# A change to a kernel

A Trainium2 kernel in raw Bass. Each change is traced through the code before it is run; then its result is given, and at the end why.

## The inputs

From the reference program:

~~~python
D_MODEL = 1024
BATCH = 1
SEQ = 256
DEPTH = 2
MOBA_HEADS = 8
HEAD_DIM = 64
MOBA_BLOCK = 256
MOBA_TOPK = 3
MOBA_Q_CHUNK = 16
MLA_HEADS = 8
MLA_Q_LORA = 384
MLA_KV_LORA = 256
MLA_NOPE = 64
MLA_ROPE = 32
MLA_V = 64
ROPE_THETA = 10000.0
DIFF_HEADS = 4
DIFF_QK = 64
DIFF_V = 2 * DIFF_QK
PLE_DIM = 256
Q_BLOCK = 128
NORM_EPS = 1e-5
NEG = -1e30
MOBA_W = MOBA_HEADS * HEAD_DIM
MLA_W = MLA_HEADS * MLA_V
DIFF_W = DIFF_HEADS * DIFF_V
DIFF_QK_W = DIFF_HEADS * 2 * DIFF_QK
IN_SIZES = (MOBA_W, MOBA_W, MOBA_W, MOBA_W,
            MLA_Q_LORA, MLA_KV_LORA, MLA_ROPE, MLA_W,
            DIFF_QK_W, DIFF_QK_W, DIFF_W, DIFF_W)
IN_WIDTH = sum(IN_SIZES)
N_BRANCH = 3
ALPHA = (2 * DEPTH) ** 0.25
BETA = (8 * DEPTH) ** -0.25
D_MIX = D_MODEL
GROUP_DIM = 64
W_A = D_MIX // 4
W_SSD = D_MIX // 2
W_CONF = D_MIX - W_A - W_SSD
A_CONV = 3
SSD_HEAD_DIM = 64
SSD_HEADS = W_SSD // SSD_HEAD_DIM
SSD_GROUPS = 2
SSD_STATE = 128
SSD_CONV = 4
SSD_CHUNK = 128
CONF_KERNEL = 31
def setup_inputs(seed=0):
    out = dict(first_inputs(seed))
    for name, value in second_inputs(seed + 1).items():
        if name != "x":
            out[name + "_2"] = value
    return out
def setup_inputs(seed=0):
    import zlib
    import numpy as np
    out = dict(_drawn_inputs(seed))
    spreads = {}
    factors = {'mla_q_norm_g': 8.0,
     'mla_kv_norm_g': 8.0,
     'diff_lambda': 2.862,
     'diff_subln_g': 8.0,
     'b_merge': 8.0,
     'conf_ln_g_2': 4.339,
     'conf_ln_b_2': 5.741,
     'norm_final_2': 8.107,
     'conv_ssd_b_2': 3.349,
     'ssd_norm_w_2': 3.432,
     'norm_ffn_2': 2.703}
    for name, (base, spread) in spreads.items():
        noise = np.random.default_rng([zlib.crc32(name.encode()), seed]).standard_normal(out[name].shape)
        drawn = base * np.exp(spread * noise) if base else spread * noise
        out[name] = __import__('jax').numpy.asarray(drawn.astype(out[name].dtype))
    for name, factor in factors.items():
        out[name] = (out[name] * factor).astype(out[name].dtype)
    return out
~~~

## The kernel

This version passes the check below. Parts that the changes do not touch are left out, as marked.

~~~python
from contextlib import ExitStack
import numpy as np
import concourse.bass as bass
from concourse import mybir
F32 = mybir.dt.float32
ACT = mybir.ActivationFunctionType
ALU = mybir.AluOpType
AX = mybir.AxisListType
P = 128
S = 256
TT = S // P
D = 1024
DT = D // P
LAYERS = 2
HEADS = 8
HD = 64
ROPE = 32
MLA_D = HD + ROPE
# ... lines 19 to 21 left out
FF = 2816
# ... lines 23 to 26 left out
RING = 3
RING_E = 6
SPLITS_E = 3
UNITS_E = 42
SLOT = 2048
# ... lines 32 to 64 left out
    half = ROPE // 2
# ... lines 66 to 84 left out
    def at(self, turn, n):
        return turn * self.per + n
class Groups:
    def __init__(self, table, full, drained_a, drained_v, banks=BANKS):
# ... lines 89 to 92 left out
        self.full, self.drained = full, {"a": drained_a, "v": drained_v}
    def index(self, name):
        return self.names.index(name)
    def nth(self, g):
        return sum(o == self.owner[g] for o in self.owner[:g + 1])
    def count(self, owner):
        return sum(o == owner for o in self.owner)
    def wait_full(self, eng, turn, name):
        eng.wait_ge(self.full.h, self.full.at(turn, self.index(name) + 1))
        return self.index(name) % self.banks
# ... lines 103 to 111 left out
BATCHES = [("moba", 0), ("moba", 1), ("diff", 0), ("diff", 1), ("mla", 0), ("mla", 1)]
# ... lines 113 to 125 left out
    x for c, br in ((1, "b"), (2, "c"))
# ... lines 127 to 129 left out
STEPS = ("A", "B", "V")
# ... lines 131 to 143 left out
TAKEN1 = [list(range(len(UNITS1[0]))), [1, 2, 0] + list(range(3, len(UNITS1[1])))]
# ... lines 145 to 153 stand in the diff
SPLIT_AT = [[u for u, kind in enumerate(kinds) if kind == "split"] for kinds in KINDS1]
ORDER2 = ([("ms", "a"), ("gg", "a"), ("gv", "v"), ("xb0", "a"), ("xb1", "a"), ("dt", "v"), ("xb2", "a"), ("xb3", "a"),
           ("ac", "a"), ("ax", "v"), ("acs", "a")]
          + [(f"acb{j}", "a") for j in range(4)]
# ... lines 158 to 165 stand in the diff
    ctx = ExitStack()
    with ctx:
        def sb(name, shape, stack=ctx):
            return stack.enter_context(nc.sbuf_tensor(name, shape, F32))
        def sb_r(name, shape, stack=ctx):
            return stack.enter_context(nc.sbuf_tensor(name, shape, mybir.dt.float32r))
        def sem(name):
            return ctx.enter_context(nc.semaphore(name))
        def signal(name, per=0):
            return Signal(sem(name), per)
        bank = [ctx.enter_context(nc.psum_tensor(f"bank{i}", [P, 512], F32)) for i in range(8)]
        m0 = ExitStack()
        ring = sb("ring", [P, RING, SLOT], m0)
        whi = sb_r("weights_high", [P, 2, SLOT], m0)
        wlo = sb_r("weights_low", [P, 2, SLOT], m0)
# ... lines 181 to 184 left out
        m0 = ExitStack()
        xh = sb_r("x_high", [P, DT, S], m0)
# ... lines 187 to 190 left out
        zeros = ctx.enter_context(nc.sbuf_tensor("zeros", [P, 512], mybir.dt.bfloat16))
# ... lines 192 to 199 stand in the diff
        kr = sb("kr", [P, S], m1)
        qb = sb("qb", [P, HEADS, S], m1)
# ... lines 202 to 210 stand in the diff
# ... lines 211 to 220 left out
        cn, merged = cq, dqk
        r1, ou = qb, kb
# ... lines 223 to 229 left out
        bc = q2[:, Q_BC:Q_BC + 16]
        hf = sb("hf", [P, 2, 2, S], m2)
        ta = sb("ta", [P, 2, 2, S], m2)
        tb = sb("tb", [P, 2, 2, S], m2)
# ... lines 234 to 249 left out
# ... lines 250 to 255 stand in the diff
        xth = sb("xth", [P, 8, S], m3)
        yt = sb("yt", [P, 2, S], m3)
        hh = sb_r("h_high", [P, DT, S], m3)
        hl = sb_r("h_low", [P, DT, S], m3)
# ... lines 260 to 274 left out
        landed = [signal(f"w_landed{i}", 16 * N_UNITS1 // RING) for i in range(RING)]
        landed_e = [signal(f"expert_w_landed{i}") for i in range(RING_E)]
        w_free = signal("w_slot_free", PLAIN1)
        eh_done, el_done, e_used = (signal(n, UNITS_E) for n in (
            "expert_w_high_done", "expert_w_low_done", "expert_unit_used"))
        hi_done, lo_done = (signal(n, 2 * len(SPLIT1)) for n in ("w_high_done", "w_low_done"))
        used = signal("split_half_used", len(SPLIT1))
        xh_ready, xl_ready = signal("x_high_ready", 4), signal("x_low_ready", 4)
        h_part, hh_ready, hl_ready = (signal(n, 4) for n in ("h_tiles_ready", "h_high_ready", "h_low_ready"))
        first_units = N_UNITS1 * LAYERS
        def split_unit(layer, q):
            if q < len(SPLIT1):
                return layer * N_UNITS1 + SPLIT_AT[layer][q]
            if layer + 1 < LAYERS:
                return (layer + 1) * N_UNITS1 + SPLIT_AT[layer + 1][q - len(SPLIT1)]
            return first_units + split_at2[q - len(SPLIT1)]
# ... lines 291 to 297 left out
        full = signal("group_full", sum(n not in STEPS for n, _ in ORDER1))
        dr_a = signal("drained_by_scalar", sum(o == "a" for _, o in ORDER1))
        dr_v = signal("drained_by_vector", sum(o == "v" for _, o in ORDER1))
        G1 = Groups([x for x in ORDER1 if x[0] not in STEPS], full, dr_a, dr_v)
# ... lines 302 to 308 left out
        gated = signal("branch_gated", 3)
        dt_neg, dt_w = signal("dt_neg_abs", 1), signal("dt_exp_plus_1", 1)
        lamp, lame = signal("lambda_sums", 1), signal("lambda_exp", 1)
# ... lines 312 to 317 stand in the diff
# ... lines 318 to 320 left out
        def unit_view(slot, cols, k):
            return ring[:, slot, 0:k * cols].rearrange("p (k n) -> p k n", n=cols)
# ... lines 323 to 326 left out
        def views(b, n=2):
            return bank[b][:, :].rearrange("p (t s) -> p t s", t=n)
        units2 = []
        FD = FF // S
        FF_FIRST, FF_LOOP = 3, (FD - 3) // 2
        for i in range(LAYERS):
# ... lines 333 to 336 left out
            if i == 0:
                assert FD % 2 == 1
                for steps, downs in [((0, 1), (0,)), ((2,), (1, 2))] + [((j, j + 1),) * 2 for j in range(3, FD, 2)]:
                    for j in steps:
                        units2 += [("ffn_w_gate_2", 0, j * S, 256, 8), ("ffn_w_up_2", 0, j * S, 256, 8)]
                    units2 += [("ffn_w_down_2", 0, j * S, 1024, 2) for j in downs]
# ... lines 343 to 361 stand in the diff
                return a[name][layer, c0:c0 + k * P, :].rearrange("(k p) n -> p k n", p=P)
            return a[name][layer, 0:k * P, c0:c0 + cols].rearrange("(k p) n -> p k n", p=P)
# ... lines 364 to 371 left out
        def unit_used(eng, turn, m, s=0):
            eng.wait_ge(e_used.h, turn * UNITS_E + s * 6 + (m + 1))
        @block.sync
        def _(sp):
            sp.dma_start(cst[:, 0:P], a["cst"][:, 0:P]).then_inc(ident_in, 16)
            sp.dma_start(y[:, 0:DT, :].rearrange("p (t a) s -> p t (a s)", t=TT),
# ... lines 378 to 385 stand in the diff
                    sp.dma_start(unit_view(u % RING, cols, k), dram.rearrange("(k p) n -> p k n", p=P)).then_inc(
                        landed[u % RING].h, 16)
# ... lines 388 to 395 stand in the diff
# ... lines 396 to 458 left out
# ... lines 459 to 466 stand in the diff
# ... lines 467 to 477 left out
        def _(pe):
            owed = [None]
            def mm(dst, w, x, start, stop, share=False):
                ins = pe.matmul(dst, w, x, start=start, stop=stop, skip_group_check=share)
                if owed[0]:
                    ins.then_inc(owed[0].h, 1)
                    owed[0] = None
                return ins
            def split_project(b, slot, lo_at, x, count):
                wh, wl = (w[:, slot, :].rearrange("p (k n) -> p k n", n=S) for w in (whi, wlo))
                for t in range(2):
                    pe.wait_ge(lo_done.h, lo_at + t)
                    cols = slice(t * P, (t + 1) * P)
                    for kk in range(DT):
                        mm(views(b)[:, t, :], wh[:, kk, cols], x[0][:, kk, :], kk == 0, False)
                        mm(views(b)[:, t, :], wh[:, kk, cols], x[1][:, kk, :], False, False)
                        ins = mm(views(b)[:, t, :], wl[:, kk, cols], x[0][:, kk, :], False, kk == DT - 1)
                    ins.then_inc((used if t == 0 else count).h, 1)
            def split_project_first(b, slot, lo_at, x, count, wait_high, wait_low):
# ... lines 497 to 505 left out
                for kk in range(DT):
                    if kk % 2 == 0:
                        wait_low(kk // 2)
                    for t in range(2):
                        ins = mm(views(b)[:, t, :], wh[:, kk, t * P:(t + 1) * P], x[1][:, kk, :], False,
# ... lines 511 to 516 stand in the diff
                for t in range(TT):
                    rows = slice(t * P, (t + 1) * P)
# ... lines 519 to 537 left out
            def layer_body(layer):
                unit, splits = [0], [0]
                def turn_to(kind):
                    at = unit[0]
                    unit[0] += 1
                    u, before = TAKEN1[layer][at], TAKEN1[layer][at - 1]
# ... lines 544 to 546 left out
                def take(cols, k):
                    u = turn_to("plain")
# ... lines 549 to 560 stand in the diff
                        G1.wait_drained(pe, layer - 1, [n for i, n in enumerate(G1.names) if i % BANKS == g][-1])
                    return G1.wait_bank(pe, layer, name)
                def project(name, w, x, k, m=P, wait_x=None):
                    b = begin(name)
                    for t in range(2):
                        for kk in range(k):
                            if wait_x and t == 0 and kk % 2 == 0:
                                wait_x(kk // 2)
                            ins = mm(views(b)[0:m, t, :], w[:, kk, t * m:(t + 1) * m], x[:, kk, :],
                                     kk == 0, kk == k - 1)
                    ins.then_inc(full.h, 1)
# ... lines 572 to 630 left out
                for name, who in ORDER1:
# ... lines 632 to 704 left out
                    elif name[:2] == "dn":
# ... lines 706 to 708 left out
                        b = begin(name)
                        mm(bank[b][:, :], ONES[P], gates[:, 2 * j:2 * j + 2, :], True, True).then_inc(full.h, 1)
# ... lines 711 to 729 stand in the diff
                                pe.wait_ge(ready.h, ready.at(layer, kk // 2 + 1))
                            ins = mm(views(b)[:, 0, :], ONES[D], src[:, kk, :], kk == 0, kk == DT - 1)
                        ins.then_inc(full.h, 1)
# ... lines 733 to 744 left out
            def owed_by(u):
                return w_free if u and kinds2[u - 1] == "plain" else None
# ... lines 747 to 752 left out
            def take(cols, k):
                u = turn_to("plain")
                unit_wait(pe, first_units + u)
                return unit_view(u % RING, cols, k)
            def take_split(count):
                turn_to("split")
                q = splits[0]
                splits[0] += 1
                return q % 2, 2 * (first_splits + q) + 1, (hh, hl), count
# ... lines 762 to 765 left out
                def begin(name):
                    return G2.wait_bank(pe, m, name)
# ... lines 768 to 889 left out
            def norm(n):
# ... lines 891 to 896 left out
                ins.then_inc(nrm["full"].h, 1)
                if n < 3:
# ... lines 899 to 910 stand in the diff
# ... lines 911 to 913 left out
            split_project_first(0, *take_split(ff_full), *wait_h(1))
# ... lines 915 to 942 stand in the diff
# ... lines 943 to 1094 left out
        def _(act):
            def fn(dst, src, func, **kw):
# ... lines 1097 to 1108 stand in the diff
                def free(t):
                    if q >= 2:
                        turn, before = layer, SPLIT1[q - 2]
                    elif layer:
# ... lines 1113 to 1123 stand in the diff
            def drain_ple(layer, j):
# ... lines 1125 to 1138 left out
            def layer_body(layer):
# ... lines 1140 to 1159 left out
                def after(name, halves=(0, 1)):
                    split1(layer, SPLIT1.index(name) + 2, halves)
                def gate_tanh(name, k):
                    b = G1.wait_full(act, layer, name)
# ... lines 1164 to 1171 stand in the diff
                        G1.wait_drained(act, layer, f"b{'abc'[j // 4 - 1]}{j % 4}")
                    for t in range(2):
# ... lines 1174 to 1181 stand in the diff
                drain(layer, "aq0", aqk[:, 0:2, :], scale)
# ... lines 1183 to 1245 left out
                for n in range(2):
# ... lines 1247 to 1252 stand in the diff
# ... lines 1253 to 1263 left out
# ... lines 1264 to 1284 stand in the diff
                    else:
                        G1.wait_drained(act, layer, "lm")
                    fn(sq[:, 2 * j:2 * j + 2, :], r1[:, 2 * j:2 * j + 2, :], ACT.Square).then_inc(ln_sq.h, 1)
# ... lines 1288 to 1313 left out
            def split2(i, free, times=0, halves=(0, 1)):
# ... lines 1315 to 1321 stand in the diff
                        act.wait_ge(used.h, first_splits + i - 1)
# ... lines 1323 to 1325 left out
            def high_ffn(g, halves=(0, 1)):
# ... lines 1327 to 1334 stand in the diff
                        G2.wait_full(act, 0, SPLIT2[len(SPLIT2) + g - 2])
                split2(len(SPLIT2) + g, free, halves=halves)
# ... lines 1337 to 1436 left out
            def gate(step, half, b):
                act.wait_ge(ff_full.h, step)
                fn(ta[:, half], views(b), ACT.Tanh, scale=0.5).then_inc(ff_t.h, 1)
# ... lines 1440 to 1442 left out
            high_ffn(4)
# ... lines 1444 to 1463 stand in the diff
# ... lines 1464 to 1539 left out
        def _(dve):
            link_at = [0, 0]
            def tt_(dst, x, z, op):
                return nc.vector.tensor_tensor(dst, x, z, op)
# ... lines 1544 to 1547 left out
            def stt(dst, x, s1, z, op0, op1):
                return nc.vector.scalar_tensor_tensor(out=dst, in0=x, scalar=s1, in1=z, op0=op0, op1=op1)
# ... lines 1550 to 1554 left out
            def layer_body(layer):
# ... lines 1556 to 1591 left out
# ... lines 1592 to 1597 stand in the diff
                    tt_(xl[:, pair, :], xT[:, pair, :], xh[:, pair, :].bitcast(F32), ALU.subtract).then_inc(
# ... lines 1599 to 1649 left out
                gate(0)
# ... lines 1651 to 1656 stand in the diff
# ... lines 1657 to 1659 left out
# ... lines 1660 to 1665 stand in the diff
                        g = gates[:, 2 * j:2 * j + 2, :]
                        G1.wait_drained(dve, layer, f"mg{4 * c + j}")
                        dst = merged[:, 2 * j:2 * j + 2, :]
# ... lines 1669 to 1672 left out
                        stt(u, g, 1.0, views(b), ALU.add, ALU.mult).then_inc(dr_v.h, 1)
                        G1.wait_drained(dve, layer, f"b{br}{j}")
# ... lines 1675 to 1684 stand in the diff
                    link(stt(u, u, 1.0, pleT[:, 2 * j:2 * j + 2, :], ALU.add, ALU.mult))
                    stt(merged[:, 2 * j:2 * j + 2, :], u, 0.5, r1[:, 2 * j:2 * j + 2, :], ALU.mult, ALU.add).then_inc(
                        r2_ready.h, 1)
                b = G1.wait_full(dve, layer, "lm")
                for j in range(4):
                    pair = slice(2 * j, 2 * j + 2)
# ... lines 1691 to 1703 left out
            def low2(i, t):
                n = first_units + split_at2[i]
                dve.wait_ge(hi_done.h, 2 * (first_splits + i) + t + 1)
                tt_(half_of(wlo[:, i % 2, :], t), half_of(ring[:, n % RING, :], t),
                    half_of(whi[:, i % 2, :], t).bitcast(F32), ALU.subtract).then_inc(lo_done.h, 1)
            def mixer(m):
                def drain(name):
# ... lines 1711 to 1717 stand in the diff
# ... lines 1718 to 1784 left out
                def state_out(j):
                    b = drain(f"ys{j}")
                    for t in range(2):
                        k = 2 * j + t
# ... lines 1789 to 1795 stand in the diff
                G2.wait_drained(dve, m, "gg")
                stt(gp[:, :, CONF_TAPS - 1:], ta[:, 0], 1.0, views(b), ALU.add, ALU.mult).then_inc(d2v.h, 1)
# ... lines 1798 to 1910 left out
            def gate_up(step, half, b):
                dve.wait_ge(ff_t.h, step)
# ... lines 1913 to 1919 stand in the diff
            with dve.Fori(0, FF_LOOP) as jj:
# ... lines 1921 to 1929 left out
            def low(turn, m, s=0):
                dve.wait_ge(eh_done.h, turn * UNITS_E + s * 6 + (m + 1))
                tt_(ewl[:, m % SPLITS_E, :], ring_e[:, slot_e(m), :], ewh[:, m % SPLITS_E, :].bitcast(F32),
                    ALU.subtract).then_inc(el_done.h, 1)
# ... lines 1934 to 2084 left out
        def _(pool):
# ... lines 2086 to 2090 left out
            nc.gpsimd.memset(ones[:, 3], 1.0 / P).then_inc(ones_set, 1)
# ... lines 2092 to 2105 stand in the diff
                pool.dma_start(par[:, :], a["params1"][layer, :, :]).then_inc(par_in.h, 16)
                for q in range(1, len(SPLIT1) + (1 if layer + 1 < LAYERS else 2)):
                    low1(layer, q)
            def low2(i, times=0):
                n = first_units + split_at2[i]
                low(n % RING, i % 2, times + (2 * (first_splits + i) + 1))
            for m in range(LAYERS):
# ... lines 2113 to 2124 left out
                        ins = nc.gpsimd.tensor_scalar(diag[:, k, t, :], ident, q2[:, c:c + 1], None, ALU.mult)
# ... lines 2126 to 2136 stand in the diff
# ... lines 2137 to 2166 left out
~~~

## The check

Each version is built for the chip and then run in the instruction-level simulator with its race detector on. The run must end, and the outputs must be finite and agree with the reference within bounds. A version can fail by a data race, a semaphore race, a deadlock, NaN or inf, wrong values, a read of memory that it has not written, or a refusal by the build. The simulator fills memory that was never written with NaN and refuses most reads of bytes that still belong to an earlier tile.

## Change 1, to the kernel above

~~~diff
--- before.py
+++ after.py
@@ -145,9 +145,12 @@
 N_UNITS1 = len(UNITS1[0])
 assert N_UNITS1 % RING == 0
 SPLIT1 = ([f"{h}{x}{n}" for h in "ad" for x in "qkv" for n in range(2)] + ["mc0", "mc1"]
-          + [f"{z}z{n}" for z in "abc" for n in range(2)] + [f"mg{j}" for j in range(12)])
+          + [f"{z}z{n}" for z in "abc" for n in range(2)]
+          + [x for c, br in enumerate("abc") for x in [f"mg{4 * c + j}" for j in range(4)] + [f"b{br}0", f"b{br}2"]]
+          + [f"ou{j}" for j in range(4)] + [f"pg{j}" for j in range(4)])
 SPLIT2 = ["gg", "gv", "xb0", "xb1", "xb2", "xb3", "ac", "ax", "z0", "z1", "ab"]
-KINDS1 = [["split" if name in ("w_in", "w_merge") and cols == 256 else "plain" for name, _, cols, _ in units]
+SPLIT_WEIGHTS = ("w_in", "w_merge", "w_a", "w_b", "w_c", "w_out", "w_pg")
+KINDS1 = [["split" if name in SPLIT_WEIGHTS and cols in (256, 512) else "plain" for name, _, cols, _ in units]
           for units in UNITS1]
 PLAIN1 = KINDS1[0].count("plain")
 assert N_UNITS1 - PLAIN1 == len(SPLIT1) and len(SPLIT1) % 2 == 0
@@ -158,8 +161,10 @@
           + [("xt0", "v"), ("xt1", "v"), ("cb0", "v"), ("cb1", "v"), ("z0", "v"), ("z1", "v"), ("ys0", "v"), ("ys1", "v"),
              ("ab", "v"), ("gn", "a"), ("cp", "v"), ("cm", "v"), ("cv", "a")]
           + [(f"wo{j}", "v") for j in range(4)])
-def half_of(unit, t):
-    return unit.rearrange("p (k t n) -> p t k n", t=2, n=P)[:, t]
+def half_of(unit, t, n=P):
+    return unit.rearrange("p (k t n) -> p t k n", t=2, n=n)[:, t]
+def half_width(name):
+    return S if name[:2] in ("ba", "bb", "bc") else P
 def quarter(unit, k):
     return unit[:, k * 512:(k + 2) * 512]
 def build_kernel(nc, a, out):
@@ -192,8 +197,14 @@
         ident = cst[:, C_IDENT:C_IDENT + P]
         ONES = {D: ones[:, 0], Q_LORA: ones[:, 1], KV_LORA: ones[:, 2], P: ones[:, 3]}
         m1 = ExitStack()
+        m0 = ExitStack()
+        mh = sb_r("merged_high", [P, DT, S], m0)
+        m0.close()
         aqk = sb("aqk", [P, 8, S], m1)
         dqk = sb("dqk", [P, 8, S], m1)
+        m0 = ExitStack()
+        ml = sb_r("merged_low", [P, DT, S], m0)
+        m0.close()
         av = sb("av", [P, TT, 512], m1)
         dv = sb("dv", [P, TT, 512], m1)
         cq = sb("cq", [P, 5, S], m1)
@@ -202,9 +213,15 @@
         kb = sb("kb", [P, HEADS, S], m1)
         mv = sb("mv", [P, TT, 512], m1)
         rot = sb("rot", [P, 2, 512], m1)
+        m0 = ExitStack()
+        yh = sb_r("y_high", [P, 12, S], m0)
+        m0.close()
         zs = sb("zs", [P, 12, S], m1)
         gates = sb("gates", [P, 8, S], m1)
         xl = sb_r("x_low", [P, DT, S], m1)
+        m0 = ExitStack()
+        yl = sb_r("y_low", [P, 12, S], m0)
+        m0.close()
         y = sb("y", [P, 12, S], m1)
         sc = sb("sc", [P, 4, 384], m1)
         pT = sb("pT", [P, 4, 384], m1)
@@ -250,6 +267,10 @@
         dtt = sb("dtt", [P, 8, TT * 8], m3)
         dtb = sb("dtb", [P, TT, 8, P], m3)
         acs = sb("acs", [P, TT, 8], m3)
+        m0 = ExitStack()
+        hfh = sb_r("hidden_high", [P, 2, 2, S], m0)
+        hfl = sb_r("hidden_low", [P, 2, 2, S], m0)
+        m0.close()
         em = sb("em", [P, 8, 384], m3)
         cbm = sb("cbm", [P, 2, 384], m3)
         xdt = sb("xdt", [P, TT, 512], m3)
@@ -312,6 +333,9 @@
         halfb = signal("half_bias", 1)
         rope_q, kroped, kall = signal("q_roped", 4), signal("k_roped", 1), signal("k_rope_spread", 1)
         mgd = signal("merged", 8)
+        y_high, y_split = signal("branch_high", 3), signal("branch_low", 3)
+        mh_ready, ml_ready = signal("merged_high_ready", 4), signal("merged_low_ready", 4)
+        rh_ready, rl_ready = signal("r_high_ready", 4), signal("r_low_ready", 4)
         r_ready = signal("r_ready", 4)
         r2_ready = signal("r_gated", 4)
         ln_sq, ln_std, normed = (signal(n, k) for n, k in (
@@ -343,19 +367,27 @@
             else:
                 units2 += [("moe_router_2", 0, 0, 8, 8)]
         assert len(units2) % RING == 0 and FFE % 512 == 0
-        kinds2 = ["split" if cols == 256 and name in ("w_in_2", "ffn_w_gate_2", "ffn_w_up_2") else "plain"
+        kinds2 = ["split" if name in ("w_in_2", "ffn_w_gate_2", "ffn_w_up_2", "ffn_w_down_2") and cols != 8 else "plain"
                   for name, _, _, cols, _ in units2]
         split_at2 = [u for u, kind in enumerate(kinds2) if kind == "split"]
+        kinds = [kind for units in KINDS1 for kind in units] + kinds2
+        FFN_UNITS = ["gate", "up"] * 2 + ["down"] + ["gate", "up"] + ["down"] * 2
+        FFN_HEAD = len(FFN_UNITS)
+        FFN_UNITS += (["gate", "up"] * 2 + ["down"] * 2) * FF_LOOP
+        assert len(FFN_UNITS) == 3 * FD
+        SPLITS_M = len(SPLIT2) + 3 * FD
         first_splits = LAYERS * len(SPLIT1)
         HS = FFE // 512
         assert UNITS_E == 6 * HS and UNITS_E % RING_E == 0 and UNITS_E % SPLITS_E == 0
         STEP_E = (("moe_w_gate_2", 0), ("moe_w_gate_2", 1), ("moe_w_up_2", 0),
                   ("moe_w_down_2", 1), ("moe_w_up_2", 1), ("moe_w_down_2", 0))
-        def slot_freed(kinds, u):
-            v = u - RING
+        def slot_freed(n):
+            if n < RING:
+                return w_free.h, n + 1
+            v = n - RING
             if kinds[v] == "plain":
-                return w_free, RING + kinds[:v + 1].count("plain")
-            return lo_done, 2 * kinds[:v + 1].count("split")
+                return w_free.h, RING + kinds[:v + 1].count("plain")
+            return lo_done.h, 2 * kinds[:v + 1].count("split")
         OVER = TOP * S // (P + 1)
         def source(name, layer, c0, cols, k):
             if name in ("ffn_w_down_2",):
@@ -378,8 +410,7 @@
                          a["x"][0].rearrange("(t p) d -> p t d", p=P)).then_inc(x_in, 16)
             for layer in range(LAYERS):
                 for u, (name, c0, cols, k) in enumerate(UNITS1[layer]):
-                    s, n = slot_freed(KINDS1[layer], u) if u >= RING else (w_free, u + 1)
-                    sp.wait_ge(s.h, s.at(layer, n))
+                    sp.wait_ge(*slot_freed(layer * N_UNITS1 + u))
                     src = {"p": "p", "w_a": "w_branch_a", "w_b": "w_branch_b", "w_c": "w_branch_c",
                            "w_pg": "w_ple_gate", "w_uq": "mla_w_uq", "w_ukv": "mla_w_ukv"}.get(name, name)
                     dram = a[src][layer, 0:k * P, c0:c0 + cols] if name != "p" else a["p"][layer, 0, :, :]
@@ -388,8 +419,7 @@
                     if layer == 0 and u == RING - 1:
                         sp.dma_start(cst[:, P:], a["cst"][:, P:]).then_inc(cst_in, 16)
             for u, unit in enumerate(units2):
-                s, n = slot_freed(kinds2, u) if u >= RING else (w_free, u + 1)
-                sp.wait_ge(s.h, s.at(LAYERS, n))
+                sp.wait_ge(*slot_freed(first_units + u))
                 sp.dma_start(unit_view(u % RING, unit[3], unit[4]), source(*unit)).then_inc(
                     landed[u % RING].h, 16)
             def load(turn, e, m, name, half, step, s=0):
@@ -459,8 +489,8 @@
         x_up = signal("x_updated")
         pad0, eps_set = sem("pads_cleared"), sem("eps_set")
         b1_end = (LAYERS + 1) * DT
-        ff_full, ff_t, ff_g, ff_h, ff_down = (signal(n) for n in (
-            "ffn_full", "ffn_tanh", "ffn_gate_done", "ffn_h_ready", "ffn_down_done"))
+        ff_full, ff_t, ff_g, ff_raw, ff_high, ff_h, ff_down = (signal(n) for n in (
+            "ffn_full", "ffn_tanh", "ffn_gate_done", "ffn_hidden", "ffn_hidden_high", "ffn_h_ready", "ffn_down_done"))
         mo_t, mo_g, mo_h, hT_full, hT_high, hT_ready = (signal(n, HS) for n in (
             "expert_tanh", "expert_silu", "expert_hidden", "hidden_turned", "hiddenT_high", "hiddenT_ready"))
         picked = signal("tokens_picked", 2)
@@ -511,6 +541,19 @@
                                  kk == DT - 1, share=True)
                         if kk == DT - 1:
                             ins.then_inc((used if t == 0 else count).h, 1)
+            def split_half(b, half, slot, lo_at, x, count):
+                wh, wl = (w[:, slot, :].rearrange("p (k n) -> p k n", n=512) for w in (whi, wlo))
+                pe.wait_ge(lo_done.h, lo_at + half)
+                for t in range(2):
+                    cols = slice(half * S + t * P, half * S + (t + 1) * P)
+                    for kk in range(4):
+                        mm(views(b)[:, t, :], wh[:, kk, cols], x[0][:, kk, :], kk == 0, False)
+                        mm(views(b)[:, t, :], wh[:, kk, cols], x[1][:, kk, :], False, False)
+                        ins = mm(views(b)[:, t, :], wl[:, kk, cols], x[0][:, kk, :], False, kk == 3)
+                    if t == 1:
+                        ins.then_inc(count.h, 1)
+                    elif half == 0:
+                        ins.then_inc(used.h, 1)
             def split_values(b, slot, lo_at, x, count):
                 wh, wl = (w[:, slot, :].rearrange("p (k n) -> p k n", n=S) for w in (whi, wlo))
                 pe.wait_ge(lo_done.h, lo_at + 1)
@@ -549,12 +592,12 @@
                     s = landed[u % RING]
                     pe.wait_ge(s.h, s.at(layer, 16 * (u // RING + 1)))
                     return unit_view(u % RING, cols, k)
-                def take_split(name):
+                def take_split(name, x=(xh, xl)):
                     turn_to("split")
                     q = splits[0]
                     splits[0] += 1
                     assert SPLIT1[q] == name
-                    return q % 2, lo_done.at(layer, 2 * q + 1), (xh, xl), full
+                    return q % 2, lo_done.at(layer, 2 * q + 1), x, full
                 def begin(name):
                     g = G1.index(name)
                     if g < BANKS and layer:
@@ -711,19 +754,22 @@
                     elif name[:2] in ("ba", "bb", "bc"):
                         j, c = int(name[2]), "abc".index(name[1])
                         if j % 2 == 0:
-                            w = take(512, 4)
+                            halves = take_split(name, (yh[:, 4 * c:4 * c + 4, :], yl[:, 4 * c:4 * c + 4, :]))
                         if j == 0:
-                            pe.wait_ge(gated.h, gated.at(layer, {"a": 1, "c": 2, "b": 3}[name[1]]))
-                        project(name, w[:, :, 256 * (j % 2):256 * (j % 2) + 256], y[:, 4 * c:4 * c + 4, :], 4)
+                            pe.wait_ge(y_split.h, y_split.at(layer, {"a": 1, "c": 2, "b": 3}[name[1]]))
+                        split_half(begin(name), j % 2, *halves)
+                    elif name == "ou0":
+                        split_project_first(begin(name), *take_split(name, (mh, ml)),
+                                            lambda j: pe.wait_ge(mh_ready.h, mh_ready.at(layer, j + 1)),
+                                            lambda j: pe.wait_ge(ml_ready.h, ml_ready.at(layer, j + 1)))
+                    elif name == "pg0":
+                        split_project_first(begin(name), *take_split(name),
+                                            lambda j: pe.wait_ge(rh_ready.h, rh_ready.at(layer, j + 1)),
+                                            lambda j: pe.wait_ge(rl_ready.h, rl_ready.at(layer, j + 1)))
                     elif name[:2] == "ou":
-                        project(name, take(256, 8), merged, 8, wait_x=None if name != "ou0" else (
-                            lambda j: pe.wait_ge(mgd.h, mgd.at(layer, 5 + j))))
-                    elif name[:2] == "pg":
-                        project(name, take(256, 8), r1, 8, wait_x=None if name != "pg0" else (
-                            lambda j: pe.wait_ge(r_ready.h, r_ready.at(layer, 1 + j))))
+                        split_project(begin(name), *take_split(name, (mh, ml)))
                     elif name in ("lm", "lv"):
                         b = begin(name)
-                        owed[0] = w_free if name == "lm" else None
                         src, ready = (merged, r2_ready) if name == "lm" else (sq, ln_sq)
                         for kk in range(DT):
                             if kk % 2 == 0:
@@ -899,12 +945,23 @@
                     keep_busy(7, 4 if n == 1 else 14)
                 if n > 1:
                     pe.wait_ge(nrm["h"].h, n - 1)
-            def down(w, x):
-                for kk in range(2):
-                    for t in range(DT):
-                        ins = mm(views(4 + t // 2)[:, t % 2, :], w[:, kk, t * P:(t + 1) * P], x[:, kk, :],
-                                 False, False, share=True)
-                return ins
+            def down(slot, lo_at, h_at, x):
+                wh, wl = (w[:, slot, :].rearrange("p (k n) -> p k n", n=D) for w in (whi, wlo))
+                for half in range(2):
+                    pe.wait_ge(lo_done.h, lo_at + half)
+                    if half == 0:
+                        pe.wait_ge(ff_h.h, h_at)
+                    for t in range(half, DT, 2):
+                        cols = slice(t * P, (t + 1) * P)
+                        for kk in range(2):
+                            mm(views(4 + t // 2)[:, half, :], wh[:, kk, cols], hfh[:, x, kk, :], False, False, share=True)
+                            mm(views(4 + t // 2)[:, half, :], wh[:, kk, cols], hfl[:, x, kk, :], False, False, share=True)
+                            ins = mm(views(4 + t // 2)[:, half, :], wl[:, kk, cols], hfh[:, x, kk, :], False, False,
+                                     share=True)
+                    ins.then_inc((used if half == 0 else ff_down).h, 1)
+            def take_down(x, step):
+                slot, lo_at, _, _ = take_split(ff_down)
+                down(slot, lo_at, step, x)
             def clear_sums():
                 for b in range(4, 8):
                     pe.matmul(bank[b][:, :], zeros[:, 0:P], zeros[:, :], start=True, stop=True)
@@ -915,28 +972,21 @@
             split_project(1, *take_split(ff_full))
             split_project(2, *take_split(ff_full))
             split_project(3, *take_split(ff_full))
-            pe.wait_ge(ff_h.h, 1)
-            down(take(1024, 2), hf[:, 0]).then_inc(ff_down.h, 1)
+            take_down(0, 1)
             split_project(0, *take_split(ff_full))
             split_project(1, *take_split(ff_full))
-            for j in (1, 2):
-                pe.wait_ge(ff_h.h, j + 1)
-                down(take(1024, 2), hf[:, j % 2]).then_inc(ff_down.h, 1)
-            u0, q0 = unit[0], splits[0]
-            n0 = first_units + u0
+            take_down(1, 2)
+            take_down(0, 3)
+            q0 = splits[0]
             with pe.Fori(0, FF_LOOP) as jj:
                 for u in range(6):
-                    owed[0] = owed_by(u0 + u)
+                    lo_at = jj * 12 + (2 * (first_splits + q0 + u) + 1)
                     if u < 4:
-                        split_project((u + 2) % 4, (q0 + u) % 2, jj * 8 + (2 * (first_splits + q0 + u) + 1), (hh, hl),
-                                      ff_full)
+                        split_project((u + 2) % 4, (q0 + u) % 2, lo_at, (hh, hl), ff_full)
                     else:
-                        s = landed[(n0 + u) % RING]
-                        pe.wait_ge(s.h, jj * 32 + 16 * ((n0 + u) // RING + 1))
-                        pe.wait_ge(ff_h.h, jj * 2 + u)
-                        down(unit_view((n0 + u) % RING, 1024, 2), hf[:, (u - 3) % 2]).then_inc(ff_down.h, 1)
+                        down((q0 + u) % 2, lo_at, jj * 2 + u, (u - 3) % 2)
             unit[0] += 6 * FF_LOOP
-            splits[0] += 4 * FF_LOOP
+            splits[0] += 6 * FF_LOOP
             mixer(1)
             norm(2)
             w = take(8, 8)
@@ -1097,12 +1147,13 @@
                 return nc.scalar.activation(dst, src, func, **kw)
             def copy(dst, src, scale=1.0):
                 return nc.scalar.activation(dst, src, ACT.Copy, scale=scale)
-            def split(slot, landed_at, q_slot, free, halves=(0, 1)):
+            def split(slot, landed_at, q_slot, free, halves=(0, 1), width=P):
                 act.wait_ge(landed[slot].h, landed_at)
                 for t in halves:
                     if free:
                         free(t)
-                    copy(half_of(whi[:, q_slot, :], t), half_of(ring[:, slot, :], t)).then_inc(hi_done.h, 1)
+                    copy(half_of(whi[:, q_slot, :], t, width), half_of(ring[:, slot, :], t, width)).then_inc(
+                        hi_done.h, 1)
             act.wait_ge(eps_set, 2)
             def split1(layer, q, halves=(0, 1)):
                 n = split_unit(layer, q)
@@ -1113,11 +1164,13 @@
                         turn, before = layer - 1, SPLIT1[q - 2]
                     else:
                         return
-                    if t == 0 and before[1] != "v":
+                    if before[0] == "b" and before[1] in "abc":
+                        G1.wait_full(act, turn, before[:2] + str(int(before[2]) + t))
+                    elif t == 0 and before[1] != "v":
                         act.wait_ge(used.h, layer * len(SPLIT1) + q - 1)
                     else:
                         G1.wait_full(act, turn, before)
-                split(n % RING, 16 * (n // RING + 1), q % 2, free, halves)
+                split(n % RING, 16 * (n // RING + 1), q % 2, free, halves, half_width((SPLIT1 + SPLIT1)[q]))
             def drain(layer, name, dst, scale=1.0, rows=slice(0, P)):
                 b = G1.wait_full(act, layer, name)
                 copy(dst, views(b)[rows], scale).then_inc(dr_a.h, 1)
@@ -1164,8 +1217,15 @@
                     if k >= 2:
                         G1.wait_drained(act, layer, ["az0", "az1", "bz0", "bz1", "cz0", "cz1"][k - 2])
                     fn(tmp[:, k % 2, :], bank[b][:, :], ACT.Tanh, scale=0.5).then_inc(z_tanh.h, 1)
+                def branch_high(n, c):
+                    part = slice(4 * c, 4 * c + 4)
+                    act.wait_ge(gated.h, gated.at(layer, n))
+                    copy(yh[:, part, :], y[:, part, :]).then_inc(y_high.h, 1)
+                def pair_high(dst, src, ready, n, done, j):
+                    act.wait_ge(ready.h, ready.at(layer, n))
+                    copy(dst[:, 2 * j:2 * j + 2, :], src[:, 2 * j:2 * j + 2, :]).then_inc(done.h, 1)
                 def merge_gate(j):
-                    if j not in (0, 3, 7, 10, 11):
+                    if j:
                         after(f"mg{j}")
                     b = G1.wait_full(act, layer, f"mg{j}")
                     if j >= 4:
@@ -1174,8 +1234,6 @@
                         ins = fn(gates[:, 2 * (j % 4) + t, :], views(b)[:, t, :], ACT.Tanh, scale=0.5,
                                  bias=par2[:, 2 * j + t:2 * j + t + 1])
                     ins.then_inc(dr_a.h, 1)
-                    if j == 7:
-                        after("mg7")
                 scale = HD ** -0.5
                 split1(layer, 1)
                 after("aq0")
@@ -1247,6 +1305,7 @@
                     gate_tanh(f"bz{n}", 2 + n)
                     after(f"bz{n}")
                 take_turned(4)
+                branch_high(1, 0)
                 for n in range(2):
                     gate_tanh(f"cz{n}", 4 + n)
                     after(f"cz{n}")
@@ -1264,21 +1323,46 @@
                 merge_gate(0)
                 merge_gate(1)
                 take_turned(5)
+                branch_high(2, 2)
                 merge_gate(2)
                 merge_gate(3)
                 take_y(5)
-                after("mg3")
-                for j in range(4, 12):
+                after("ba0")
+                branch_high(3, 1)
+                after("ba2")
+                for j in range(4, 8):
                     merge_gate(j)
+                after("bb0")
+                after("bb2")
+                for j in range(8, 12):
+                    merge_gate(j)
+                after("bc0", (0,))
+                pair_high(mh, merged, mgd, 5, mh_ready, 0)
+                after("bc0", (1,))
+                pair_high(mh, merged, mgd, 6, mh_ready, 1)
+                after("bc2", (0,))
+                pair_high(mh, merged, mgd, 7, mh_ready, 2)
+                pair_high(mh, merged, mgd, 8, mh_ready, 3)
+                after("bc2", (1,))
                 for j in range(4):
+                    if j:
+                        after(f"ou{j - 1}", (1,))
+                    if j < 3:
+                        after(f"ou{j}", (0,))
                     drain(layer, f"ou{j}", ou[:, 2 * j:2 * j + 2, :], 0.5)
+                    if j:
+                        pair_high(xh, r1, r_ready, j, rh_ready, j - 1)
+                pair_high(xh, r1, r_ready, 4, rh_ready, 3)
+                after("ou3")
                 for j in range(4):
+                    if j < 2:
+                        after(f"pg{j}")
                     b = G1.wait_full(act, layer, f"pg{j}")
                     if j >= 2:
                         act.wait_ge(r2_ready.h, r2_ready.at(layer, j - 1))
                     fn(tmp[:, j % 2, :], bank[b][:, :], ACT.Tanh, scale=0.5).then_inc(dr_a.h, 1)
                     if j == 2 or (j == 3 and layer == LAYERS - 1):
-                        after(f"mg{8 + j}")
+                        after(f"pg{j}")
                 for j in range(4):
                     if j < 3:
                         act.wait_ge(centred.h, centred.at(layer, j + 1))
@@ -1315,7 +1399,7 @@
                 n = first_units + split_at2[i]
                 split(n % RING, times + 16 * (n // RING + 1), i % 2, free, halves)
             def high2(m, name, halves=(0, 1)):
-                i = m * (len(SPLIT2) + 2 * FD) + SPLIT2.index(name)
+                i = m * SPLITS_M + SPLIT2.index(name)
                 before = SPLIT2[SPLIT2.index(name) - 2]
                 def free(t):
                     if t == 0:
@@ -1327,8 +1411,10 @@
                 def free(t):
                     if g >= 2 and t == 0:
                         act.wait_ge(used.h, first_splits + len(SPLIT2) + g - 1)
+                    elif g >= 2 and FFN_UNITS[g - 2] == "down":
+                        act.wait_ge(ff_down.h, FFN_UNITS[:g - 1].count("down"))
                     elif g >= 2:
-                        act.wait_ge(ff_full.h, g - 1)
+                        act.wait_ge(ff_full.h, g - 1 - FFN_UNITS[:g - 1].count("down"))
                     elif t == 0:
                         act.wait_ge(used.h, first_splits + len(SPLIT2) + g - 1)
                     else:
@@ -1444,20 +1530,29 @@
             gate(3, 1, 2)
             high_ffn(5)
             high_ffn(6)
+            high_ffn(7)
             gate(5, 0, 0)
-            high_ffn(7)
-            def high_loop(jj, g):
+            high_ffn(8)
+            def high_loop(jj, k):
+                g = FFN_HEAD + k
+                before = FFN_UNITS[:g - 1]
                 def free(t):
                     if t == 0:
-                        act.wait_ge(used.h, jj * 4 + (first_splits + len(SPLIT2) + g - 1))
+                        act.wait_ge(used.h, jj * 6 + (first_splits + len(SPLIT2) + g - 1))
+                    elif before[-1] == "down":
+                        act.wait_ge(ff_down.h, jj * 2 + before.count("down"))
                     else:
-                        act.wait_ge(ff_full.h, jj * 4 + (g - 1))
+                        act.wait_ge(ff_full.h, jj * 4 + (len(before) - before.count("down")))
                 split2(len(SPLIT2) + g, free, jj * 32)
             with act.Fori(0, FF_LOOP) as jj:
-                for half in range(2):
-                    high_loop(jj, 8 + 2 * half)
-                    gate(jj * 4 + (7 + 2 * half), 1 - half, 2 - 2 * half)
-                    high_loop(jj, 9 + 2 * half)
+                high_loop(jj, 0)
+                high_loop(jj, 1)
+                high_loop(jj, 2)
+                gate(jj * 4 + 7, 1, 2)
+                high_loop(jj, 3)
+                high_loop(jj, 4)
+                gate(jj * 4 + 9, 0, 0)
+                high_loop(jj, 5)
             mixer(1)
             norm(2)
             def high(turn, m, s=0):
@@ -1592,6 +1687,14 @@
                 def gate(c):
                     stt(y[:, 4 * c:4 * c + 4, :], zs[:, 4 * c:4 * c + 4, :], 0.5, y[:, 4 * c:4 * c + 4, :],
                         ALU.mult, ALU.mult).then_inc(gated.h, 1)
+                def branch_low(n, c):
+                    part = slice(4 * c, 4 * c + 4)
+                    dve.wait_ge(y_high.h, y_high.at(layer, n))
+                    tt_(yl[:, part, :], y[:, part, :], yh[:, part, :].bitcast(F32), ALU.subtract).then_inc(y_split.h, 1)
+                def pair_low(dst, src, high, ready, done, j):
+                    pair = slice(2 * j, 2 * j + 2)
+                    dve.wait_ge(ready.h, ready.at(layer, j + 1))
+                    tt_(dst[:, pair, :], src[:, pair, :], high[:, pair, :].bitcast(F32), ALU.subtract).then_inc(done.h, 1)
                 def x_low(i):
                     dve.wait_ge(xh_ready.h, xh_ready.at(layer, i + 1))
                     pair = slice(2 * i, 2 * i + 2)
@@ -1651,6 +1754,7 @@
                 softmax(4)
                 silu2("bz0", 0, 2)
                 silu2("bz1", 1, 3)
+                branch_low(1, 0)
                 silu2("cz0", 0, 4)
                 silu2("cz1", 1, 5)
                 softmax(5)
@@ -1660,6 +1764,7 @@
                 gate(2)
                 dve.wait_ge(y_ready.h, y_ready.at(layer, 6))
                 gate(1)
+                branch_low(2, 2)
                 for c, br in enumerate("abc"):
                     for j in range(4):
                         b = G1.wait_full(dve, layer, f"b{br}{j}")
@@ -1675,10 +1780,18 @@
                         if c == 2:
                             dve.wait_ge(mgd.h, mgd.at(layer, j + 1))
                         tt_(dst, dst, u, ALU.add).then_inc(mgd.h, 1)
+                        if c == 2 and j:
+                            pair_low(ml, merged, mh, mh_ready, ml_ready, j - 1)
+                    if c == 0:
+                        branch_low(3, 1)
+                pair_low(ml, merged, mh, mh_ready, ml_ready, 3)
                 for j in range(4):
                     G1.wait_drained(dve, layer, f"ou{j}")
                     stt(r1[:, 2 * j:2 * j + 2, :], xT[:, 2 * j:2 * j + 2, :], ALPHA, ou[:, 2 * j:2 * j + 2, :],
                         ALU.mult, ALU.add).then_inc(r_ready.h, 1)
+                    if j:
+                        pair_low(xl, r1, xh, rh_ready, rl_ready, j - 1)
+                pair_low(xl, r1, xh, rh_ready, rl_ready, 3)
                 for j in range(4):
                     G1.wait_drained(dve, layer, f"pg{j}")
                     u = tmp[:, j % 2, :].rearrange("p (t s) -> p t s", t=2)
@@ -1711,7 +1824,7 @@
                     return G2.wait_full(dve, m, name)
                 def low(name, halves=(0, 1)):
                     for t in halves:
-                        low2(m * (len(SPLIT2) + 2 * FD) + SPLIT2.index(name), t)
+                        low2(m * SPLITS_M + SPLIT2.index(name), t)
                 dve.wait_ge(par2_in.h, par2_in.at(m, par2_in.per))
                 for c0, c1 in ((Q_CS, Q_DS), (Q_CC, Q_CCB), (Q_CG, Q_CB + 2)):
                     ins = ts(q2[:, c0:c1], q2[:, c0:c1], 0.5)
@@ -1789,7 +1902,7 @@
                         ins = stt(cat[:, 2 + k, :], xc[:, k, :], q2[:, Q_DS + k:Q_DS + k + 1], views(b)[:, t, :],
                                   ALU.mult, ALU.add)
                     ins.then_inc(d2v.h, 1)
-                dve.wait_ge(lo_done.h, 2 * (first_splits + m * (len(SPLIT2) + 2 * FD) + 2))
+                dve.wait_ge(lo_done.h, 2 * (first_splits + m * SPLITS_M + 2))
                 low("xb0")
                 dve.wait_ge(pad0, 3)
                 b = drain("gv")
@@ -1913,7 +2026,11 @@
                 stt(tb[:, half], ta[:, half], 1.0, views(b), ALU.add, ALU.mult).then_inc(ff_g.h, 1)
                 dve.wait_ge(ff_g.h, step)
                 dve.wait_ge(ff_full.h, step * 2)
-                stt(hf[:, half], tb[:, half], 0.5, views(b + 1), ALU.mult, ALU.mult).then_inc(ff_h.h, 1)
+                stt(hf[:, half], tb[:, half], 0.5, views(b + 1), ALU.mult, ALU.mult).then_inc(ff_raw.h, 1)
+                dve.wait_ge(ff_raw.h, step)
+                nc.vector.tensor_copy(hfh[:, half], hf[:, half]).then_inc(ff_high.h, 1)
+                dve.wait_ge(ff_high.h, step)
+                tt_(hfl[:, half], hf[:, half], hfh[:, half].bitcast(F32), ALU.subtract).then_inc(ff_h.h, 1)
             gate_up(1, 0, 0)
             gate_up(2, 1, 2)
             gate_up(3, 0, 0)
@@ -2092,14 +2209,15 @@
             nc.gpsimd.memset(zeros[:, 0:256], 0.0).then_inc(w_free.h, RING)
             nc.gpsimd.memset(kr[0:HD, :], 0.0).then_inc(ones_set, 1)
             nc.gpsimd.memset(zeros[:, 256:512], 0.0).then_inc(ones_set, 1)
-            def low(slot, q_slot, hi_at):
+            def low(slot, q_slot, hi_at, width=P):
                 for t in range(2):
                     pool.wait_ge(hi_done.h, hi_at + t)
-                    nc.gpsimd.tensor_tensor(half_of(wlo[:, q_slot, :], t), half_of(ring[:, slot, :], t),
-                                            half_of(whi[:, q_slot, :], t).bitcast(F32), ALU.subtract).then_inc(
+                    nc.gpsimd.tensor_tensor(half_of(wlo[:, q_slot, :], t, width), half_of(ring[:, slot, :], t, width),
+                                            half_of(whi[:, q_slot, :], t, width).bitcast(F32), ALU.subtract).then_inc(
                         lo_done.h, 1)
             def low1(layer, q):
-                low(split_unit(layer, q) % RING, q % 2, 2 * (layer * len(SPLIT1) + q) + 1)
+                low(split_unit(layer, q) % RING, q % 2, 2 * (layer * len(SPLIT1) + q) + 1,
+                    half_width((SPLIT1 + SPLIT1)[q]))
             low1(0, 0)
             for layer in range(LAYERS):
                 pool.wait_ge(x_ready.h, x_ready.at(layer, DT))
@@ -2126,11 +2244,11 @@
                 ins.then_inc(diag_ready.h, 1)
                 if m == 0:
                     pool.wait_ge(lo_done.h, 2 * (first_splits + len(SPLIT2) + 2))
-                    for g in range(2, 8):
+                    for g in range(2, FFN_HEAD):
                         low2(len(SPLIT2) + g)
                     with pool.Fori(0, FF_LOOP) as jj:
-                        for g in range(8, 12):
-                            low2(len(SPLIT2) + g, jj * 8)
+                        for g in range(FFN_HEAD, FFN_HEAD + 6):
+                            low2(len(SPLIT2) + g, jj * 12)
 _LARGE = ['x', 'p', 'w_in', 'mla_w_uq', 'mla_w_ukv', 'w_branch_a', 'w_branch_b', 'w_branch_c', 'w_merge', 'w_out',
           'w_ple_gate', 'w_ple', 'w_in_2', 'w_out_2', 'ffn_w_gate_2', 'ffn_w_up_2', 'ffn_w_down_2', 'moe_router_2',
           'moe_w_gate_2', 'moe_w_up_2', 'moe_w_down_2']
~~~

### Trace

1. The diff, hunk by hunk.
 - `SPLIT1` gains the branch units, `ou*` and `pg*`; `KINDS1` makes their weights split.
 - `half_of` takes a width; `half_width` gives S=256 for `ba/bb/bc`, otherwise P=128.
 - New aliased buffers: `mh` (at `aqk`), `ml` (at `av`+`dv`), `yh` (at `zs`), `yl` (at `y`), `hfh`/`hfl` (at `em`).
 - New signals: `y_high`, `y_split`, `mh_ready`, `ml_ready`, `rh_ready`, `rl_ready`, `ff_raw`, `ff_high`.
 - `kinds2` splits the down weights; `slot_freed` becomes global; `SPLITS_M`, `FFN_UNITS`.
 - PE: `split_half`, new `take_split`, the branch/`ou`/`pg` arms, `down`, the FFN loop.
 - ACT: `split` width, `split1` free rule, `branch_high`, `pair_high`, moved `after` calls, `high_ffn`, `high_loop`.
 - DVE: `branch_low`, `pair_low`, three-part hidden split in `gate_up`.
 - Pool: `low` width and loop ranges.

2. Numbering of `SPLIT1`. aq..dv 0-11, mc 12-13, z 14-19, mg0-3 20-23, ba0 24, ba2 25, mg4-7 26-29, bb0 30, bb2 31, mg8-11 32-35, bc0 36, bc2 37, ou 38-41, pg 42-45. The total is 46, even, so `q % 2` alternates across layers as the assert wants. Is every q split once? `merge_gate(1..3)` give 23, 24, 25; `after("ba0")`, `after("ba2")` give 26, 27; `merge_gate(4..7)` give 28-31; bb0, bb2 give 32, 33; `merge_gate(8..11)` give 34-37; bc0, bc2 give 38, 39; ou0-ou3 give 40-43; pg0, pg1 give 44, 45; pg2 gives 46 and pg3, last layer only, 47. The caller for 22 lies in omitted lines. For q=46, 47 `(SPLIT1 + SPLIT1)[q]` is aq0, aq1, width P. The printed numbering closes.

3. Aliases. `yh` has 12*S elements, exactly `zs`. `branch_high` waits `gated` at n before writing part c, and `gate(c)` has read that part of `zs` by then; order 0, 2, 1 matches (1,0), (2,2), (3,1). `yl` is exactly `y`; `tt_(yl[:, part, :], y[:, part, :], yh...)` works in place on equal addresses after the ACT copy has finished through `y_high`. PE waits `y_split` 1, 2, 3 for a, c, b. Closed by those waits.

4. `mh` is 8*S over `aqk`; `ml` is 2048 elements over `av` and `dv`, 1024 each. `pair_high` waits `mgd` 5..8, the final additions. `pair_low` waits `mh_ready`; PE waits both per pair in `split_project_first`. The words are written before being read. `hfh`+`hfl` take 2048 elements of `em`'s 3072; `ff_raw`, `ff_high`, `ff_h` chain the three DVE instructions, and a same-engine read after write does need that wait by the Trainium skill's Vector engine page. This closes.

5. FFN down halves. In `down`, weights viewed with n=1024 are read in blocks `t*P` for t = half, half+2, ...; with k=2 these are exactly the even, then odd 128-blocks of the slot. `half_of(..., P)` gives the same parity halves. Predecessor gate/up units also use 128-blocks of alternating parity. So waiting for half 0 of the old unit frees exactly half 0 of the new one. Loop steps: 6 splits per trip, 12 `lo_done`, 6 `used`, 4 `ff_full`, 2 `ff_down`; `jj * 12`, `jj * 6`, `jj * 4`, `jj * 2` agree. First trip k=0, g=9: predecessor `FFN_UNITS[7]` is a down, count 2, correct.

6. The same parity question for the branch units. Slot of 2048 elements as sixteen 128-blocks. Width 128: half 0 = blocks 0,2,4,...,14; half 1 = 1,3,...,15. Width 256: half 0 = 0,1,4,5,8,9,12,13; half 1 = 2,3,6,7,10,11,14,15. These are different sets. Does `free` account for it where the width changes between unit q-2 and unit q in the same `whi` slot?

7. Take q=30 (bb0), issued by `merge_gate(6)` through `after("mg6")`. `before` is `SPLIT1[28]`, mg6. It is not a branch unit, so t=0 runs `act.wait_ge(used.h, layer * len(SPLIT1) + q - 1)`, value 29 in layer 0. `split_project` for mg6 increments `used` after its t=0 matmuls, raising it to 29. At that point PE goes on to t=1, reading `wh[:, kk, 128:256]` and the matching `wl`: odd blocks 1,3,5,...,15. ACT then does `copy(half_of(whi[:, q_slot, :], 0, 256), ...)`, writing blocks 0,1,4,5,8,9,12,13. Blocks 1, 5, 9, 13 are both being read by PE and written by ACT.

8. Does anything else order them? `merge_gate(6)` calls `after` before `G1.wait_full(act, layer, "mg6")`. Earlier ACT waits in `merge_gate(5)` are full of mg5 and drained of ba1, which do not imply the end of mg6. The landing wait follows the ring: the load waits `lo_done` of the unit three earlier, and that Pool increment follows `hi_done` of that same earlier unit. Neither names the second half of mg6. `G1.wait_full(act, turn, before)` comes only at t=1, after the first copy. So nothing printed orders the write after PE's reads. Pool's `low(t=0)` follows `hi_done` alone and likewise overwrites `wlo` blocks 1, 5, 9, 13, which mg6's t=1 reads too.

9. The reverse transition, q=26 (mg4) over ba0. t=0 waits `G1.wait_full(act, turn, "ba0")`; ACT writes even blocks. `split_half` with half 1 for ba1 reads columns 256:512 of each k, blocks 2,3,6,7,10,11,14,15. Blocks 2, 6, 10, 14 overlap while only ba0 is known finished. The wait on ba1 comes with t=1, too late. The same shape occurs at q=27, 32, 33, and q=38, 39 (`after("bc0", (0,))`, `after("bc2", (0,))`); the other direction at q=24, 25, 31, 36, 37. For q=24 the omitted `ORDER1` could hide an extra ordering through `take_turned(5)`; q=30 has no such step between.

10. Is the PE side also short of data? `split_half` for half 0 waits `lo_at`, half 1 `lo_at + 1`, with 256-wide halves written at those counts; consistent. The fault is only in the freeing direction.

11. Could a deadlock come first? `after("ba0")` needs ba0 and ba1 full; PE needs `y_split` 1, which DVE gives before `softmax(5)` after ACT's `branch_high(1, 0)`. DVE's `branch_low(2, 2)` needs `y_high` 2, already issued by ACT before `take_y(5)`. `branch_high(3, 1)` needs `gated` 3, which follows `take_y(5)`. No cycle appears in the printed lines.

12. Weighing. Aliases, counts and the down path hold up. The half-slot handover between 128-wide and 256-wide halves leaves ACT writes to `whi` (and Pool writes to `wlo`) unordered with PE reads of the preceding unit, already in layer 0. With unlucky timing it would also corrupt values, but the unordered access itself is present on every schedule. The forecast is a data race in the weight split buffers, at a transition between merge and branch units.

Verdict before the run: it fails with a data race (chance of passing: 7 in 100).

### Result

The version failed with a data race.

~~~text
RaceCondition: Single-core race (core 0)
WRITE(weights_high) without proper synchronization with prior op READ(weights_high) which is Pool instruction #61, but this WRITE is only synchronized with Pool instructions through #60.
Prior Instruction I-15169 :  PL TensorTensor wait:S[w_high_done]>=46 out=[dt.float32r@weights_low_set+128:[[4096, 128], [256, 8], [1, 128]]] in=[dt.float32@ring_set+128:[[6144, 128], [256, 8], [1, 128]], dt.float32@weights_high_set+128:[[4096, 128], [256, 8], [1, 128]]] op=AluOpType.subtract  update:S[w_low_done]++1
Current Instruction I-10929 : ACT Activation wait:S[split_half_used]>=23 out=[dt.float32r@weights_high_set:[[4096, 128], [512, 4], [1, 256]]] in=[dt.float32@ring_set+4096:[[6144, 128], [512, 4], [1, 256]], 0, 1, 0] func=ActivationFunctionType.Copy  update:S[w_high_done]++1
~~~

## Trying a fix

Steps 6 and 9 found it: `split_half_used>=23` is `q=24`, ba0; `w_high_done>=46` is Pool's second-half read of mg2. Width changes need whole-unit frees. Separately, ACT and Pool now split only 33 FFN units; mixer 1's gg and gv lost their lookahead, so both are added after the loops.

~~~diff
--- before.py
+++ after.py
@@ -1166,6 +1166,6 @@
                         return
                     if before[0] == "b" and before[1] in "abc":
-                        G1.wait_full(act, turn, before[:2] + str(int(before[2]) + t))
-                    elif t == 0 and before[1] != "v":
+                        G1.wait_full(act, turn, before[:2] + str(int(before[2]) + 1))
+                    elif t == 0 and before[1] != "v" and half_width((SPLIT1 + SPLIT1)[q]) == half_width(before):
                         act.wait_ge(used.h, layer * len(SPLIT1) + q - 1)
                     else:
@@ -1554,4 +1554,6 @@
                 gate(jj * 4 + 9, 0, 0)
                 high_loop(jj, 5)
+            high_ffn(3 * FD)
+            high_ffn(3 * FD + 1)
             mixer(1)
             norm(2)
@@ -2250,4 +2252,6 @@
                         for g in range(FFN_HEAD, FFN_HEAD + 6):
                             low2(len(SPLIT2) + g, jj * 12)
+                    for g in range(3 * FD, 3 * FD + 2):
+                        low2(len(SPLIT2) + g)
 _LARGE = ['x', 'p', 'w_in', 'mla_w_uq', 'mla_w_ukv', 'w_branch_a', 'w_branch_b', 'w_branch_c', 'w_merge', 'w_out',
           'w_ple_gate', 'w_ple', 'w_in_2', 'w_out_2', 'ffn_w_gate_2', 'ffn_w_up_2', 'ffn_w_down_2', 'moe_router_2',
~~~

The full count now awaited follows PE's wait for both `lo_done` halves, so it orders the PE and Pool reads before the new write. The earlier waits for bc1 and bc3 need no later `mh_ready`, so no cycle appears. The added pair restores `lo_done` to `SPLITS_M + 2` units, which DVE awaits in mixer 1. The main risks are left-out mixer lines that already split gg and gv, and a further alias race that the first one hid. Chance of passing: 72 in 100.

The patched version passed the check.

The run confirms that the two parts together pass; the patched version was not run on a chip. It cures the fault: where the width changes, the first copy now waits for the whole previous unit, at the price of the half-unit overlap there. The pair added after the loops was not tested alone, and the need for it rests partly on mixer lines left out. The added splits of gg and gv also start only once the loops are over.

## Why change 1 failed

The rule comes from the message and the code: a half-0 wait is enough for the new half 0 only if every block of the new half 0 lies in the old half 0. Before the change every split unit had halves of the same 128-wide blocks, so `used`, raised after PE's half 0, covered PE's reads and, through the `lo_done` wait before them, Pool's, except for the `v` units, whose full count was awaited. A whole-unit count covers both halves, since PE's half 1 has waited for Pool's second `lo_done`.

The second rule is one of counting: the units that the next phase expects to be split ahead must be split either by the loop or, as in the patch, by lines after it. Before the change the ranges ended two units past the FFN, at mixer 1's gg and gv; change 1 ends them at its last unit.

A chip could be harmed: the Trainium skill's page "Trainium Architecture — The Big Picture" calls unsynchronised access by independent engines a real hazard. A late Pool core would subtract ba0's high part from mg2. PE's half-1 reads likely race too (not run).

The trace in hindsight. Steps 6 to 9 decided it; step 9 lists q=24, the reported write. Step 7 worked q=30 with PE as reader; the message names Pool's read of mg2's odd blocks.

Step 12 is false in "Aliases, counts and the down path hold up". FD=11 and FF_LOOP=4. The earlier kernel's Pool range ended at 8+4*4=24=2*FD+2, covering mixer 1's gg and gv. Change 1 ends at 9+6*4=33=3*FD, so nothing printed splits those two, and DVE's wait for `2 * (first_splits + m * SPLITS_M + 2)` at m=1 likely starves. No run tested this alone; the patched version supplies the pair and passed. Step 11 tested only the branch waits.

The result settles step 9's doubt that omitted `ORDER1` lines might order q=24: they do not.

To carry over. When half-slot handovers meet units split at a different width, list the blocks each half covers for old and new unit, and check every reader of the old half, including the engine computing the low part. When a loop's splits per trip change, recount how far it ran ahead into the next phase.
